# A change to a kernel

A Trainium2 kernel in Tile for eight cores. Each change is traced through the code before it is run; then its result is given, and at the end why.

## The inputs

From the reference program:

~~~python
D_MODEL = 1024
BATCH = 1
SEQ = 1024
DEPTH = 2
N_A_LAYERS = DEPTH // 2
N_B_LAYERS = DEPTH - N_A_LAYERS
A_HEADS = 8
A_HEAD_DIM = 64
A_INNER = A_HEADS * 2 * A_HEAD_DIM
B_HEADS = 16
B_KV_HEADS = 2
B_HEAD_DIM = 64
B_GROUP = B_HEADS // B_KV_HEADS
B_INNER = B_HEADS * B_HEAD_DIM
WINDOW = 128
Q_BLOCK = 128
EPS = 1e-6
ADA_STD = 0.02
kernel_name = "yoco_diffattn_swa_sink_hybrid"
_drawn_inputs = setup_float32
def setup_float32(seed: int = 0) -> dict:
    key = jax.random.key(0)
    ks = iter(jax.random.split(key, 32))
    nrm = lambda shape, std: std * jax.random.normal(next(ks), shape, dtype=jnp.float32)
    gain = lambda shape: 1.0 + nrm(shape, 0.02)
    d = D_MODEL
    kv_width = 2 * B_KV_HEADS * B_HEAD_DIM
    return {
        "x": nrm((BATCH, SEQ, d), 1.0),
        "c": nrm((BATCH, d), 1.0),
        "a_norm_g": gain((N_A_LAYERS, d)),
        "a_ada_w": nrm((N_A_LAYERS, d, 3 * d), ADA_STD),
        "a_ada_b": nrm((N_A_LAYERS, 3 * d), 0.02),
        "a_w_in": nrm((N_A_LAYERS, d, 4 * A_INNER), d ** -0.5),
        "a_q_norm_g": gain((N_A_LAYERS, A_HEAD_DIM)),
        "a_k_norm_g": gain((N_A_LAYERS, A_HEAD_DIM)),
        "a_lambda_q1": nrm((N_A_LAYERS, A_HEAD_DIM), 0.1),
        "a_lambda_k1": nrm((N_A_LAYERS, A_HEAD_DIM), 0.1),
        "a_lambda_q2": nrm((N_A_LAYERS, A_HEAD_DIM), 0.1),
        "a_lambda_k2": nrm((N_A_LAYERS, A_HEAD_DIM), 0.1),
        "a_subln_g": gain((N_A_LAYERS, 2 * A_HEAD_DIM)),
        "a_w_out": nrm((N_A_LAYERS, A_INNER, d), A_INNER ** -0.5),
        "kv_norm_g": gain((d,)),
        "kv_ada_w": nrm((d, 2 * d), ADA_STD),
        "kv_ada_b": nrm((2 * d,), 0.02),
        "w_kv": nrm((d, kv_width), d ** -0.5),
        "kv_k_norm_g": gain((B_HEAD_DIM,)),
        "b_norm_g": gain((N_B_LAYERS, d)),
        "b_ada_w": nrm((N_B_LAYERS, d, 3 * d), ADA_STD),
        "b_ada_b": nrm((N_B_LAYERS, 3 * d), 0.02),
        "b_w_in": nrm((N_B_LAYERS, d, 2 * B_INNER), d ** -0.5),
        "b_q_norm_g": gain((N_B_LAYERS, B_HEAD_DIM)),
        "b_sinks": nrm((N_B_LAYERS, B_HEADS), 0.5),
        "b_w_out": nrm((N_B_LAYERS, B_INNER, d), B_INNER ** -0.5),
    }
def setup_float32(seed=0):
    import zlib
    import numpy as np
    out = dict(_drawn_inputs(seed))
    spreads = {}
    factors = {'a_norm_g': 8.0,
     'a_ada_b': 3.403,
     'a_q_norm_g': 8.0,
     'a_k_norm_g': 8.0,
     'a_lambda_q1': 4.281,
     'a_lambda_k1': 8.0,
     'a_lambda_q2': 8.0,
     'a_subln_g': 8.0,
     'kv_norm_g': 8.0,
     'kv_ada_b': 8.0,
     'kv_k_norm_g': 8.0,
     'b_norm_g': 8.0,
     'b_ada_b': 7.593,
     'b_q_norm_g': 8.0,
     'b_sinks': 6.439}
    for name, (base, spread) in spreads.items():
        noise = np.random.default_rng([zlib.crc32(name.encode()), seed]).standard_normal(out[name].shape)
        drawn = base * np.exp(spread * noise) if base else spread * noise
        out[name] = __import__('jax').numpy.asarray(drawn.astype(out[name].dtype))
    for name, factor in factors.items():
        out[name] = (out[name] * factor).astype(out[name].dtype)
    return out
def setup_inputs():
    return {k: jnp.asarray(v).astype(jnp.bfloat16) for k, v in setup_float32(0).items()}
~~~

## The kernel

This version passes the check below. Parts that the changes do not touch are left out, as marked.

~~~python
from concourse import bass, mybir
from concourse.kernels.custom_comms.mesh import (
    tile_mesh_allgather_device,
    tile_mesh_alltoall_device,
)
from concourse.replica_groups import get_cc_xor_peer_info
F32 = mybir.dt.float32
F16 = mybir.dt.float16
BF = mybir.dt.bfloat16
ALU = mybir.AluOpType
ACT = mybir.ActivationFunctionType
AX = mybir.AxisListType
RG = [list(range(8))]
# ... lines 14 to 24 left out
def kernel(tc, ins, outs):
    nc = tc.nc
    out = outs[0]
    pid = nc.partition_id()
    from contextlib import ExitStack
    es = ExitStack()
    with es:
        const = es.enter_context(tc.sbuf_pool(name="const", bufs=1))
        wts = es.enter_context(tc.sbuf_pool(name="wts", bufs=1))
        ps_cm = tc.psum_pool(name="psa", bufs=1)
        ps = ps_cm.__enter__()
        early_cm = tc.sbuf_pool(name="early", bufs=1)
        early = early_cm.__enter__()
        E = mybir.EngineType
        sync_dep = mybir.DependencyInfo(mybir.DependencyClass.Sync, mybir.DependencyReason.DATA)
        crow = early.tile([8, 128], BF, name="crow")
        x_own = const.tile([128, 1024], BF, name="x_own")
        wada_a = early.tile([128, 8, 384], BF, name="wada_a", tag="wada")
        w_in = wts.tile([128, 8, 512], BF, name="w_in")
        def ld_win(j):
            return nc.sync.dma_start(
                out=w_in[:, :, j * 128:(j + 1) * 128],
                in_=ins["a_w_in"][0, :, bass.ds(pid * 128 + j * 1024, 128)].rearrange("(k p) c -> p k c", p=128),
# ... lines 48 to 57 stand in the diff
                              in_=ins["a_ada_w"][0, k0 * 128:k0 * 128 + 512, :].rearrange("(k p) c -> p k c", p=128))
# ... lines 59 to 65 stand in the diff
        def load_vectors(dst, parts):
            for lo, hi, src in parts:
                nc.gpsimd.dma_start(out=dst[lo:hi, :], in_=src.rearrange("(a p) -> a p", p=128))
        def load_small():
            o = 0
            for nm, n in (("a_q_norm_g", 64), ("a_k_norm_g", 64), ("a_lambda_q1", 64), ("a_lambda_q2", 64),
                          ("a_lambda_k1", 64), ("a_lambda_k2", 64), ("a_subln_g", 128),
                          ("kv_k_norm_g", 64), ("b_q_norm_g", 64), ("b_sinks", 16)):
                src = ins[nm]
                src = src[:].unsqueeze(0) if len(src.shape) == 1 else src[0:1, :]
                nc.gpsimd.dma_start(out=srow[0:1, o:o + n], in_=src)
                o += n
        def late_loads(after):
            def ld(out, in_):
                d = nc.sync.dma_start(out=out, in_=in_)
                tc.add_manual_dep(d.ins, after.ins.name, sync_dep, reason="pace loads behind the first exchange")
            wada_b = early.tile([128, 8, 640], BF, name="wada_b", tag="wada")
# ... lines 83 to 89 stand in the diff
            ld(w_oa[:], ins["a_w_out"][0].rearrange("(k p) c -> p k c", p=128))
            ld(w_kv[:], ins["w_kv"][:, :].rearrange("(k p) c -> p k c", p=128))
            for j in range(2):
                ld(w_bi[:, :, j * 1024:(j + 1) * 1024],
                   ins["b_w_in"][0, :, j * 1024:(j + 1) * 1024].rearrange("(k p) c -> p k c", p=128))
            return wada_b, w_oa, w_kv, w_bi
# ... lines 96 to 99 left out
        load_vectors(vrow, ((8, 11, ins["a_ada_b"][0, :]), (0, 8, ins["a_norm_g"][0, :])))
        nh = const.tile([128, 128], F32, name="nh")
        nc.vector.memset(nh[:], -0.5)
        dm = early.tile([128, 512], BF, name="dm")
        nc.vector.memset(dm[:], 0.0)
        idb = const.tile([128, 128], BF, name="idb")
        nc.vector.tensor_copy(out=idb[:], in_=idf[:])
        idh = const.tile([128, 128], F16, name="idh")
        nc.vector.tensor_copy(out=idh[:], in_=idf[:])
        ones_b = const.tile([128, 128], BF, name="ones_b")
# ... lines 110 to 112 left out
        ones_h = const.tile([128, 128], F16, name="ones_h")
        nc.vector.memset(ones_h[:], 1.0)
        def warm(n):
            wm = ps.tile([128, 1024], F32, name="wm", tag="s", bufs=2)
            for _ in range(n):
                nc.tensor.matmul(wm[:, 0:512], lhsT=idb[:], rhs=dm[:], start=True, stop=True)
        def rsq(dst, ss, n, width, eps=EPS):
            tmp = const.tile([128, width], F32, name="rsq_tmp", tag=f"rsq{width}", bufs=2)
            nc.gpsimd.tensor_scalar(out=tmp[:], in0=ss, scalar1=1.0 / n, scalar2=eps, op0=ALU.mult, op1=ALU.add)
            return nc.gpsimd.tensor_tensor(out=dst, in0=tmp[:], in1=nh[:, 0:width], op=ALU.pow)
        vps = ps.tile([128, 8], BF, name="vps", tag="tr", bufs=3)
        nc.tensor.transpose(vps[:], crow[:], idb[0:8, 0:8])
# ... lines 125 to 127 left out
        nc.scalar.activation(out=cth[:], in_=cv[:], func=ACT.Tanh, scale=0.5)
        sc = const.tile([128, 8], F32, name="sc")
        nc.vector.scalar_tensor_tensor(out=sc[:], in0=cth[:], scalar=1.0, in1=cv[:], op0=ALU.add, op1=ALU.mult)
        nc.vector.tensor_scalar(out=sc[:], in0=sc[:], scalar1=0.5, scalar2=None, op0=ALU.mult)
        schl = const.tile([128, 8, 2], F16, name="schl")
# ... lines 133 to 142 left out
        flag = const.tile([128, 1], F32, name="flag")
        nc.vector.tensor_copy(out=slope[:], in_=tbl[:, bass.ds(pid, 1)])
        nc.vector.tensor_copy(out=flag[:], in_=tbl[:, bass.ds(pid + 8, 1)])
        junk = early.tile([128, 1024], BF, name="junk")
        ssx = const.tile([128, 1], F32, name="ssx")
        nc.scalar.activation(out=junk[:], in_=x_own[:], func=ACT.Square, accum_out=ssx[:])
        def columns(rows, n, name):
            vp = ps.tile([128, n], BF, name="vp", tag="tr", bufs=3)
            nc.tensor.transpose(vp[:], rows[0:n, :], idb[0:n, 0:n])
# ... lines 152 to 155 left out
        def gate_diags(vec24, name):
            dg = const.tile([128, 8, 128], F16, name=name, tag="dg")
            for k in range(8):
                nc.scalar.activation(out=dg[:, k, :], in_=idf[:], func=ACT.Copy, scale=vec24[:, 16 + k:17 + k])
            return dg
        def gate_rows(dg, dst, tag, bufs):
            for hf in range(2):
                gp = ps.tile([128, 512], F32, name="gp", tag=tag, bufs=bufs)
                nc.tensor.matmul(gp[:], lhsT=ones_h[:], rhs=dg[:, hf * 4:hf * 4 + 4, :].rearrange("p a b -> p (a b)"),
                                 start=True, stop=True)
                nc.scalar.copy(out=dst[:, hf * 512:(hf + 1) * 512], in_=gp[:])
        gate_a = const.tile([128, 1024], F16, name="gate_a")
        gate_b = const.tile([128, 1024], F16, name="gate_b")
        def ada(w, nv, bias, name, extra=0):
            pt = ps.tile([128, nv, 2], F32, name=f"adaps_{name}", tag="tr", bufs=3)
            for v in range(nv):
                for k in range(8):
                    nc.tensor.matmul(pt[:, v, :], lhsT=w[:, k, v * 128:(v + 1) * 128], rhs=schl[:, k, :],
                                     start=(k == 0), stop=(k == 7))
            mine = const.tile([128, nv + extra], F32, name=f"mine_{name}")
            nc.vector.tensor_reduce(out=mine[:, 0:nv], in_=pt[:], axis=AX.X, op=ALU.add)
            last = nc.vector.tensor_tensor(out=mine[:, 0:nv], in0=mine[:, 0:nv], in1=bias, op=ALU.add)
            ev = const.tile([128, 8, nv + extra], F32, name=f"every_{name}")
# ... lines 179 to 185 stand in the diff
        nc.gpsimd.iota(nd[:], pattern=[[1, 256]], base=-128, channel_multiplier=-1,
                       allow_small_or_imprecise_dtypes=True)
        nc.gpsimd.affine_select(out=nd[:], in_=nd[:], pattern=[[-1, 256]], base=128, channel_multiplier=1,
# ... lines 189 to 195 stand in the diff
        nc.gpsimd.iota(biasA[:], pattern=[[1, 1024]], base=-896, channel_multiplier=-1,
                       allow_small_or_imprecise_dtypes=True)
        nc.gpsimd.affine_select(out=biasA[:], in_=biasA[:], pattern=[[-1, 1024]], base=896, channel_multiplier=1,
                                compare_op=ALU.is_ge, fill=-1.0e30)
        warm(6)
        adaA = const.tile([128, 24], F32, name="adaA")
        nc.vector.tensor_copy(out=adaA[:].rearrange("p (r f) -> p r f", r=8), in_=evA[:, :, 0:3])
        gs = const.tile([128, 8], F32, name="gs")
        nc.vector.scalar_tensor_tensor(out=gs[:], in0=adaA[:, 8:16], scalar=1.0, in1=vec[:, 0:8],
                                       op0=ALU.add, op1=ALU.mult)
        shl = const.tile([128, 8, 2], F16, name="shl")
        nc.vector.tensor_copy(out=shl[:, :, 0], in_=adaA[:, 0:8])
        nc.vector.tensor_tensor(out=shl[:, :, 1], in0=adaA[:, 0:8], in1=shl[:, :, 0], op=ALU.subtract)
        whi = wts.tile([128, 8, 512], F16, name="whi")
        wlo = wts.tile([128, 8, 256], F16, name="wlo")
        sW = const.tile([128, 512], F32, name="sW")
        srw = const.tile([2, 512], F32, name="srw")
        def shift_mm(c):
            sps = ps.tile([2, 256], F32, name="sps", tag="tr", bufs=3)
            for k in range(8):
                nc.tensor.matmul(sps[:], lhsT=shl[:, k, :], rhs=w_in[:, k, c], start=(k == 0), stop=(k == 7))
            return sps
        def shift_bc(c):
            sbp = ps.tile([128, 256], F32, name="sbp", tag="tr", bufs=3)
            nc.tensor.matmul(sbp[:], lhsT=ones_f[:], rhs=srw[:, c], start=True, stop=True)
# ... lines 221 to 261 stand in the diff
        def post1(t):
            pq = pqs[t]
            rx = evA[:, t, 3:4]
            qk = work.tile([128, 256], F32, name="qk", bufs=3)
            nc.vector.scalar_tensor_tensor(out=qk[:], in0=pq[:, 0:256], scalar=rx, in1=sW[:, 0:256],
                                           op0=ALU.mult, op1=ALU.add)
            sq = work.tile([128, 256], F32, name="sq", bufs=3)
            nc.gpsimd.tensor_tensor(out=sq[:], in0=qk[:], in1=qk[:], op=ALU.mult)
            quv[t] = qk, sq
        def post1v(t):
            qk, sq = quv[t]
            rx = evA[:, t, 3:4]
            pq = pqs.pop(t)
            nc.vector.scalar_tensor_tensor(out=vz[:, t, :], in0=pq[:, 256:512], scalar=rx,
                                           in1=sW[:, 256:512], op0=ALU.mult, op1=ALU.add)
            th = work.tile([128, 128], F32, name="th", bufs=3)
            nc.scalar.activation(out=th[:], in_=vz[:, t, 128:256], func=ACT.Tanh, scale=0.5)
            zz = work.tile([128, 128], F32, name="zz", bufs=3)
            quv[t] = qk, sq, th, zz
        def post2(t):
            qk, sq, th, zz = quv[t]
            ssq = work.tile([128, 4], F32, name="ssq", bufs=2)
            nc.vector.tensor_reduce(out=ssq[:], in_=sq[:].rearrange("p (a b) -> p a b", a=4), axis=AX.X, op=ALU.add)
            rq = work.tile([128, 4], F32, name="rq", bufs=2)
            rsq(rq[:], ssq[:], 64.0, 4)
            nc.gpsimd.tensor_tensor(out=zz[:], in0=vz[:, t, 128:256], in1=gsub[:], op=ALU.mult)
            quv[t] = qk, rq, th, zz
        def post3(t):
            qk, rq, th, zz = quv.pop(t)
            qn = work.tile([128, 256], F32, name="qn", bufs=2)
            nc.vector.tensor_tensor(out=qn[:, 0:128].rearrange("p (a b) -> p a b", a=2),
                                    in0=qk[:, 0:128].rearrange("p (a b) -> p a b", a=2),
                                    in1=rq[:, 0:2].unsqueeze(2).to_broadcast([128, 2, 64]), op=ALU.mult)
            for s in range(2, 4):
                c = slice(s * 64, (s + 1) * 64)
# ... lines 297 to 307 stand in the diff
            blk = blks.pop(t)
            tq = ps.tile([128, 4, 128], F16, name="tq", tag="tr", bufs=3)
            for b in range(4):
                nc.tensor.transpose(tq[:, b, :], blk[:, b, :], idh[:])
            nc.scalar.copy(out=qkT[:, :, tok], in_=tq[:])
        def scores(t):
            tok = slice(t * 128, (t + 1) * 128)
            L = 128 * (t + 1)
            sp = [ps.tile([128, 1024], F32, name="sp", tag="s", bufs=2) for _ in range(2)]
            for c0 in range(0, L, 512):
                c1 = min(L, c0 + 512)
                for i, (a, b) in enumerate(((0, 1), (0, 3), (2, 1))):
                    for s in range(2):
                        rows = slice(64 * s, 64 * s + 64)
                        nc.tensor.matmul(sp[s][:, c0:c1], lhsT=qkT[rows, a, tok], rhs=qkT[rows, b, c0:c1],
                                         start=(i == 0), stop=(i == 2))
            return sp
        def soften(t, sp):
            L = 128 * (t + 1)
            off = 1024 - L
            S = [work.tile([128, 1024], F32, name="S", bufs=4) for _ in range(2)]
# ... lines 329 to 331 left out
            for s in range(2):
                nc.vector.tensor_tensor_reduce(
                    out=S[s][:, 0:L], in0=sp[s][:, 0:L], in1=biasA[:, off:1024], scale=-1.0,
                    scalar=3.0e38, op0=ALU.add, op1=ALU.min, accum_out=nm[:, s:s + 1])
                ee = work.tile([128, 1024], BF, name="ee", bufs=4)
                nc.scalar.activation(out=ee[:, 0:L], in_=S[s][:, 0:L], func=ACT.Exp, scale=-1.0,
                                     bias=nm[:, s:s + 1], accum_out=rs[:, s:s + 1])
                e.append(ee)
            return e, rs
        def weights(e, rs):
            rc = work.tile([128, 2], F32, name="rc", bufs=3)
            nc.vector.reciprocal(out=rc[:], in_=rs[:])
            nc.vector.tensor_tensor(out=rc[:], in0=rc[:], in1=cf[:], op=ALU.mult)
            dgs = work.tile([128, 2, 128], F16, name="dgs", bufs=3)
            for s in range(2):
                nc.vector.tensor_scalar(out=dgs[:, s, :], in0=idh[:], scalar1=rc[:, s:s + 1], scalar2=None, op0=ALU.mult)
            return e, dgs
        def attend(t, e, dgs):
            aT = work.tile([128, 8, 128], BF, name="aT", bufs=3)
            for b0 in range(0, t + 1, 4):
                b1 = min(t + 1, b0 + 4)
                ta = ps.tile([128, 4, 128], F32, name="ta", tag="tr", bufs=3)
# ... lines 354 to 357 left out
                cp = nc.vector.tensor_copy if t >= 5 and b0 else nc.scalar.copy
                cp(out=aT[:, b0:b1, :], in_=ta[:, 0:b1 - b0, :])
            return aT
        def attend_v(t, aT):
            po = ps.tile([128, 128], F32, name="po", tag="tr", bufs=3)
# ... lines 363 to 370 left out
        def attend_n(t, po, ro):
            o2 = work.tile([128, 128], F16, name="o2", bufs=3)
            nc.vector.scalar_tensor_tensor(out=o2[:], in0=po[:], scalar=ro[:, 0:1], in1=z_sb[:, t, :],
                                           op0=ALU.mult, op1=ALU.mult)
            return o2
        def attend_o(t, o2):
# ... lines 377 to 383 stand in the diff
                nc.vector.tensor_scalar(out=whi[:, k, 0:256], in0=w_in[:, k, 0:256], scalar1=gs[:, k:k + 1],
# ... lines 385 to 398 stand in the diff
                nc.vector.tensor_scalar(out=whi[:, k, 256:512], in0=w_in[:, k, 256:512], scalar1=gs[:, k:k + 1],
                                        scalar2=None, op0=ALU.mult)
            else:
# ... lines 402 to 410 stand in the diff
            bp = ps.tile([128, 512], F32, name="bp", tag="s", bufs=2)
            nc.tensor.matmul(bp[:, 0:hi - lo], lhsT=ones_b[0:1, :], rhs=srow[0:1, lo:hi], start=True, stop=True)
            nc.vector.tensor_copy(out=bc[:, lo:hi], in_=bp[:, 0:hi - lo])
        gA = const.tile([128, 64], F32, name="gA")
        nc.vector.scalar_tensor_tensor(out=gA[:], in0=bc[:, 0:64], scalar=0.125, in1=bc[:, 64:128],
                                       op0=ALU.mult, op1=ALU.mult)
        gsub = const.tile([128, 128], F32, name="gsub")
# ... lines 418 to 424 stand in the diff
            st[n] = soften(order[n], st[n])
        def norms(n):
            st[n] = weights(*st[n])
        def diag(n):
            at[n] = attend(order[n], *st.pop(n))
        def value(n):
            pv[n] = attend_v(order[n], at.pop(n))
        def gated(n):
            ot[n] = attend_n(order[n], *pv.pop(n))
        def flip(n):
            attend_o(order[n], ot.pop(n))
# ... lines 436 to 442 stand in the diff
                soft(j - 4)
            post3(j - 1)
            if 0 <= j - 4:
                norms(j - 4)
            if 0 <= j - 5:
                value(j - 5)
            if 0 <= j - 2:
                project_t(j - 2)
            if 0 <= j - 6:
# ... lines 452 to 459 stand in the diff
                lamt = const.tile([128, 2, 64], F32, name="lamt")
                nc.vector.tensor_tensor(out=lamt[:], in0=bc[:, 128:256].rearrange("p (a b) -> p a b", a=2),
                                        in1=bc[:, 256:384].rearrange("p (a b) -> p a b", a=2), op=ALU.mult)
                lams = const.tile([128, 2], F32, name="lams")
                nc.vector.tensor_reduce(out=lams[:], in_=lamt[:], axis=AX.X, op=ALU.add)
# ... lines 465 to 467 left out
                nc.vector.scalar_tensor_tensor(out=lam[:], in0=lame[:, 0:1], scalar=0.2, in1=lame[:, 1:2],
                                               op0=ALU.add, op1=ALU.subtract)
                lab = const.tile([128, 1], F32, name="lab")
                nc.vector.scalar_tensor_tensor(out=lab[:], in0=lam[:], scalar=-1.0, in1=lam[:], op0=ALU.mult, op1=ALU.max)
# ... lines 472 to 474 left out
                nc.vector.scalar_tensor_tensor(out=cf[:, 1:2], in0=lam[:], scalar=-1.0, in1=cf[:, 0:1],
                                               op0=ALU.mult, op1=ALU.mult)
                epsA = const.tile([128, 1], F32, name="epsA")
                nc.vector.scalar_tensor_tensor(out=epsA[:], in0=cf[:, 0:1], scalar=EPS, in1=cf[:, 0:1],
                                               op0=ALU.mult, op1=ALU.mult)
                sinkb = bc[:, 640:656]
                nsink = const.tile([128, 16], F32, name="nsink")
                nc.vector.tensor_scalar(out=nsink[:], in0=sinkb, scalar1=-1.0, scalar2=None, op0=ALU.mult)
                nc.vector.tensor_scalar(out=biasA[:], in0=biasA[:], scalar1=slope[:, 0:1], scalar2=None, op0=ALU.mult)
                dgA = gate_diags(adaA, "dgA")
            if j == 2:
                gate_rows(dgA, gate_a, "tr", 3)
                gB = const.tile([128, 64], F32, name="gB")
# ... lines 488 to 493 stand in the diff
                score(j - 3)
            if j == 4:
                mB, evB, _ = ada(wada_b, 5, vec2[:, 16:21], "b")
            if j == 6:
                tile_mesh_allgather_device(tc, evB[:], mB[:], "R p f -> S p R f", replica_groups=RG)
# ... lines 499 to 533 left out
        kvv = const.tile([128, 16], F32, name="kvv")
        nc.vector.tensor_copy(out=kvv[:].rearrange("p (r f) -> p r f", r=8), in_=evB[:, :, 0:2])
        bvv = const.tile([128, 24], F32, name="bvv")
        nc.vector.tensor_copy(out=bvv[:].rearrange("p (r f) -> p r f", r=8), in_=evB[:, :, 2:5])
        gkv = const.tile([128, 8], F32, name="gkv")
        nc.vector.scalar_tensor_tensor(out=gkv[:], in0=kvv[:, 8:16], scalar=1.0, in1=vec2[:, 0:8],
                                       op0=ALU.add, op1=ALU.mult)
        gb = const.tile([128, 8], F32, name="gb")
        nc.vector.scalar_tensor_tensor(out=gb[:], in0=bvv[:, 8:16], scalar=1.0, in1=vec2[:, 8:16],
                                       op0=ALU.add, op1=ALU.mult)
# ... lines 544 to 546 left out
        ps = es.enter_context(tc.psum_pool(name="psb", bufs=1, reuse_waits="tile"))
        work = es.enter_context(tc.sbuf_pool(name="workb", bufs=1, reuse_waits="tile"))
        def mm(name, shape=(128, 512)):
            return ps.tile(list(shape), F32, name=name, tag="mm", bufs=3)
        oA = work.tile([128, 8, 128], F16, name="oA")
        tile_mesh_alltoall_device(tc, oA[:], oT[:], "R p S f -> S p R f", replica_groups=RG)
        dgB = gate_diags(bvv, "dgB")
        gate_rows(dgB, gate_b, "tr", 2)
        kprev = work.tile([128, 3, 128], F16, name="kprev")
        nc.gpsimd.memset(kprev[:], 0.0)
# ... lines 557 to 559 left out
        wm = ps.tile([128, 512], F32, name="wm2", tag="s", bufs=3)
        for _ in range(6):
            nc.tensor.matmul(wm[:], lhsT=idh[:], rhs=whi[:, 0, :], start=True, stop=True)
        h_tok = work.tile([128, 1024], F32, name="h_tok")
        hss = work.tile([128, 4], F32, name="hss")
        for qd in range(4):
            cs = slice(qd * 256, (qd + 1) * 256)
            hp = mm("hp")
# ... lines 568 to 572 left out
            nc.vector.tensor_tensor(out=ht[:], in0=hp[:, 0:256], in1=gate_a[:, cs], op=ALU.mult)
            nc.vector.tensor_tensor(out=h_tok[:, cs], in0=ht[:], in1=x_own[:, cs], op=ALU.add)
            hj = work.tile([128, 256], BF, name="hj", bufs=2)
            nc.scalar.activation(out=hj[:], in_=h_tok[:, cs], func=ACT.Square, accum_out=hss[:, qd:qd + 1])
        w_ob = work.tile([128, 8, 1024], BF, name="w_ob")
        wl = nc.sync.dma_start(out=w_ob[:], in_=ins["b_w_out"][0].rearrange("(k p) c -> p k c", p=128))
        tc.add_manual_dep(wl.ins, got_oa.ins.name, sync_dep, reason="keep the exchange ahead of the load")
        hs1 = work.tile([128, 1], F32, name="hs1")
        nc.vector.tensor_reduce(out=hs1[:], in_=hss[:], axis=AX.X, op=ALU.add)
        rh = work.tile([128, 1], F32, name="rh")
        rsq(rh[:], hs1[:], 1024.0, 1)
        hn = work.tile([128, 1024], F16, name="hn")
        ukv = work.tile([128, 8, 128], F16, name="ukv")
        ub = work.tile([128, 8, 128], F16, name="ub")
        tn = [ps.tile([128, 4, 128], F16, name="tn", tag="tr", bufs=2) for _ in range(2)]
        for hf in range(2):
            cs = slice(hf * 512, (hf + 1) * 512)
# ... lines 590 to 600 stand in the diff
        qps = []
        def q_mm(hf):
            qp = mm("qp")
            for k in range(8):
                nc.tensor.matmul(qp[:], lhsT=ub[:, k, :], rhs=w_bi[:, k, hf * 512:(hf + 1) * 512],
                                 start=(k == 0), stop=(k == 7))
            qps.append(qp)
        q_mm(0)
        kcur = work.tile([128, 3, 128], F16, name="kcur")
# ... lines 610 to 612 left out
            nc.scalar.activation(out=kj[:], in_=kp[:, g * 64:(g + 1) * 64], func=ACT.Square, accum_out=kss[:, g:g + 1])
        nc.scalar.copy(out=kcur[:, 2, :], in_=kp[:, 128:256])
        kr = work.tile([128, 2], F32, name="kr")
        rsq(kr[:], kss[:], 64.0, 2)
        kd = work.tile([128, 2, 2, 64], F16, name="kd")
        for g in range(2):
# ... lines 619 to 642 stand in the diff
            sqq = work.tile([128, 512], F32, name="sqq", bufs=2)
            nc.scalar.activation(out=sqq[:], in_=qps[hf][:], func=ACT.Square)
            qss = work.tile([128, 8], F32, name="qss", bufs=2)
            nc.vector.tensor_reduce(out=qss[:], in_=sqq[:].rearrange("p (a b) -> p a b", a=8), axis=AX.X, op=ALU.add)
            qr = work.tile([128, 8], F32, name="qr", bufs=2)
            rsq(qr[:], qss[:], 64.0, 8)
            nc.vector.tensor_tensor(out=qr[:], in0=qr[:], in1=isl[:, hf * 8:hf * 8 + 8], op=ALU.mult)
            qh = work.tile([128, 8, 64], F16, name="qh", bufs=2)
            nc.vector.tensor_tensor(out=qh[:], in0=qps[hf][:].rearrange("p (a b) -> p a b", a=8),
                                    in1=qr[:].unsqueeze(2).to_broadcast([128, 8, 64]), op=ALU.mult)
            qhs.append(qh)
        def q_turn(hf):
            tqb = ps.tile([128, 4, 128], F16, name="tqb", tag="tr", bufs=2)
# ... lines 656 to 661 stand in the diff
            for k in range(8):
                nc.tensor.matmul(zp[:], lhsT=ub[:, k, :], rhs=w_bi[:, k, 1024 + hf * 512:1024 + (hf + 1) * 512],
                                 start=(k == 0), stop=(k == 7))
            zt = work.tile([128, 512], F32, name="zt", bufs=2)
# ... lines 666 to 676 stand in the diff
        ofin = work.tile([128, 1024], F16, name="ofin")
        ofT = work.tile([128, 8, 128], F16, name="ofT")
# ... lines 679 to 685 stand in the diff
            for b, src in ((0, kprev), (1, kcur)):
                for i in range(2):
                    rows = slice(i * 64, i * 64 + 64)
                    nc.tensor.matmul(sps[i][:, b * 128:(b + 1) * 128], lhsT=qT[rows, p, :], rhs=src[rows, g, :],
                                     start=True, stop=True)
            ebs[p] = []
            for i in range(2):
                h = 2 * p + i
                Sb = work.tile([128, 256], F32, name="Sb", bufs=4)
                nc.vector.tensor_tensor_reduce(out=Sb[:], in0=sps[i][:, 0:256], in1=nd[:],
                                               scale=-(2.0 ** (-8.0 * (h + 1) / 16)),
                                               scalar=nsink[:, h:h + 1], op0=ALU.add, op1=ALU.min,
                                               accum_out=nmb[:, h:h + 1])
                eb = work.tile([128, 256], F16, name="eb", bufs=6)
                nc.scalar.activation(out=eb[:], in_=Sb[:], func=ACT.Exp, scale=-1.0, bias=nmb[:, h:h + 1],
                                     accum_out=lb[:, h:h + 1])
                ebs[p].append(eb)
        def b_turn(p):
            tp = ps.tile([128, 4, 128], F16, name="tpb", tag="tr", bufs=2)
            for i, eb in enumerate(ebs.pop(p)):
                for b in range(2):
                    nc.tensor.transpose(tp[:, 2 * i + b, :], eb[:, b * 128:(b + 1) * 128], idh[:])
            pT = work.tile([128, 4, 128], F16, name="pT", bufs=3)
            cp = nc.scalar.copy if p % 3 == 2 else nc.vector.tensor_copy
            cp(out=pT[:], in_=tp[:])
            pts[p] = pT
        def b_value(p):
            g = p // 4
            pT = pts.pop(p)
            for i in range(2):
                c = (2 * p + i) % 8 * 64
                for b, src in ((0, kprev), (1, kcur)):
                    nc.tensor.matmul(ob[g][:, c:c + 64], lhsT=pT[:, 2 * i + b, :], rhs=src[:, 2, g * 64:(g + 1) * 64],
                                     start=(b == 0), stop=(b == 1))
        rl = work.tile([128, 16], F32, name="rl")
        def b_finish(p0, p1):
            hs = slice(2 * p0, 2 * p1)
# ... lines 723 to 725 left out
            cs = slice(p0 * 128, p1 * 128)
            es_ = work.tile([128, n], F32, name="es_", tag=f"es{n}", bufs=2)
            nc.vector.tensor_tensor(out=es_[:], in0=nmb[:, hs], in1=sinkb[:, hs], op=ALU.add)
            nc.scalar.activation(out=es_[:], in_=es_[:], func=ACT.Exp)
            nc.vector.tensor_tensor(out=rl[:, hs], in0=lb[:, hs], in1=es_[:], op=ALU.add)
            nc.vector.reciprocal(out=rl[:, hs], in_=rl[:, hs])
            on = work.tile([128, n, 64], F32, name="on", tag=f"on{n}", bufs=2)
            nc.vector.scalar_tensor_tensor(out=on[:], in0=ob[g][:, c0:c0 + 64 * n].rearrange("p (a b) -> p a b", a=n),
                                           scalar=0.5, in1=rl[:, hs].unsqueeze(2).to_broadcast([128, n, 64]),
                                           op0=ALU.mult, op1=ALU.mult)
            nc.vector.tensor_tensor(out=ofin[:, cs], in0=on[:].rearrange("p a b -> p (a b)"),
                                    in1=zsb[:, cs], op=ALU.mult)
        def b_flip(p0, p1):
            tf = ps.tile([128, 4, 128], F16, name="tf", tag="tr", bufs=2)
            for j in range(p0, p1):
                nc.tensor.transpose(tf[:, j - p0, :], ofin[:, j * 128:(j + 1) * 128], idh[:])
            nc.scalar.copy(out=ofT[:, p0:p1, :], in_=tf[:, 0:p1 - p0, :])
        def b_out(hf, k0, k1):
            if k0 == 0:
                yps.append(mm("yp"))
            for k in range(k0, k1):
                nc.tensor.matmul(yps[hf][:], lhsT=ofT[:, k, :], rhs=w_ob[:, k, hf * 512:(hf + 1) * 512],
                                 start=(k == 0), stop=(k == 7))
        def b_store(hf):
            for qd in (2 * hf, 2 * hf + 1):
                c = (qd % 2) * 256
                cs = slice(qd * 256, (qd + 1) * 256)
                yt = work.tile([128, 256], F32, name="yt", bufs=2)
                nc.vector.tensor_tensor(out=yt[:], in0=yps[hf][:, c:c + 256], in1=gate_b[:, cs], op=ALU.mult)
                nc.vector.tensor_tensor(out=y[:, qd, :], in0=yt[:], in1=h_tok[:, cs], op=ALU.add)
        for p in range(8 + 2):
            if p < 8:
                b_scores(p)
            if 0 <= p - 1 < 8:
# ... lines 760 to 765 stand in the diff
                b_flip(0, 4)
                b_out(0, 0, 4)
            if p == 8:
                b_finish(4, 6)
                b_out(1, 0, 4)
        b_flip(4, 6)
# ... lines 772 to 779 left out
        with tc.collective(replica_groups=RG, shared_outs=[w_bi[:, 0:4, :]], sems=4,
                           alternate_barrier_sems=True) as cc:
            for arm in tc.SwitchCoreId([E.Pool], n=128):
                r = arm.logical % 8
                if r:
                    peer = get_cc_xor_peer_info(arm.logical, r)
                    for qd in range(4):
                        cc.remote_dma(yall[:, qd, r, :], y[:, qd, :], remote_sem=cc.sems[qd], pid=peer.peer_pid,
                                      routing_id=peer.peer_routing_id, dma_engine_mask=peer.peer_dma_mask)
                else:
                    cc.wait_entry_barrier(synchronizes=[])
                    for qd in range(4):
                        n = sum(get_cc_xor_peer_info(arm.logical ^ k, k).peer_dma_mask.bit_count() for k in range(1, 8))
                        cc.wait_inc(cc.sems[qd], n, acquire=[yall[:, qd]])
        for qd in range(4):
            cs = slice(qd * 256, (qd + 1) * 256)
# ... lines 796 to 798 left out
~~~

## The check

Each version is built for the chip and then run in the instruction-level simulator with its race detector on. The run must end, and the outputs must be finite and agree with the reference within bounds. A version can fail by a data race, a semaphore race, a deadlock, NaN or inf, wrong values, a read of memory that it has not written, or a refusal by the build. The simulator fills memory that was never written with NaN and refuses most reads of bytes that still belong to an earlier tile. Tile gives a tile its slot at its first write; tiles of one tag take their slots in the order in which the code first writes them, while other ready work may be reordered; a deadlock over slots is found when the kernel is built.

## Change 1, to the kernel above

~~~diff
--- before.py
+++ after.py
@@ -48,10 +48,6 @@
             )
         front = tc.manual_schedule(engines={E.SP, E.PE, E.DVE, E.Activation, E.Pool})
         front.__enter__()
-        x_sb = {}
-        def ld_x(t):
-            x_sb[t] = early.tile([128, 1024], BF, name="x_sb", bufs=5)
-            return nc.sync.dma_start(out=x_sb[t][:], in_=ins["x"][0, t * 128:(t + 1) * 128, :])
         nc.scalar.dma_start(out=crow[:], in_=ins["c"][0, :].rearrange("(a p) -> a p", p=128))
         for k0 in (0, 4):
             nc.sync.dma_start(out=wada_a[:, k0:k0 + 4, :],
@@ -59,7 +55,6 @@
         nc.sync.dma_start(out=x_own[:], in_=ins["x"][0, bass.ds(pid * 128, 128), :])
         ld_win(0)
         ld_win(1)
-        ld_x(0)
         vrow = early.tile([12, 128], BF, name="vrow")
         vrow2 = early.tile([21, 128], BF, name="vrow2")
         srow = early.tile([1, 656], BF, name="srow")
@@ -83,7 +78,7 @@
             w_oa = wts.tile([128, 8, 1024], BF, name="w_oa")
             w_kv = wts.tile([128, 8, 256], BF, name="w_kv")
             w_bi = wts.tile([128, 8, 2048], BF, name="w_bi")
-            for d in [ld_win(2), ld_win(3)] + [ld_x(t) for t in range(1, 8)]:
+            for d in [ld_win(2), ld_win(3)]:
                 tc.add_manual_dep(d.ins, after.ins.name, sync_dep, reason="pace loads behind the first exchange")
             ld(wada_b[:, :, 0:256], ins["kv_ada_w"][:, :].rearrange("(k p) c -> p k c", p=128))
             ld(wada_b[:, :, 256:640], ins["b_ada_w"][0].rearrange("(k p) c -> p k c", p=128))
@@ -179,7 +174,18 @@
             return mine, ev, last
         mA, evA, mA_i = ada(wada_a, 3, vec[:, 8:11], "a", 1)
         mA_i = rsq(mA[:, 3:4], ssx[:], 1024.0, 1)
-        tile_mesh_allgather_device(tc, evA[:], mA[:], "R p f -> S p R f", replica_groups=RG)
+        xTo = early.tile([128, 8, 128], BF, name="xTo")
+        xp = ps.tile([128, 8, 128], BF, name="xp", tag="tr", bufs=3)
+        for k in range(8):
+            nc.tensor.transpose(xp[:, k, :], x_own[:, k * 128:(k + 1) * 128], idb[:])
+        nc.vector.tensor_copy(out=xTo[:], in_=xp[:])
+        xT = const.tile([128, 8, 1024], BF, name="xT")
+        with tc.collective(replica_groups=RG, shared_outs=[evA[:], xT[:]], sems=2) as cc:
+            n0 = cc.remote_dma_broadcast_einops(evA[:], mA[:], remote_sem=cc.sems[0], repeat="R p f -> S p R f")
+            n1 = cc.remote_dma_broadcast_einops(xT[:], xTo[:].rearrange("p a b -> p (a b)"), remote_sem=cc.sems[1],
+                                                repeat="R p f -> S p R f")
+            cc.wait_inc(cc.sems[0], n0, acquire=[evA[:]])
+            cc.wait_inc(cc.sems[1], n1, acquire=[xT[:]])
         wada_b, w_oa, w_kv, w_bi = late_loads(mA_i)
         load_small()
         nd = const.tile([128, 256], F32, name="nd")
@@ -189,7 +195,6 @@
                                 compare_op=ALU.is_ge, fill=-1.0e30)
         nc.gpsimd.affine_select(out=nd[:], in_=nd[:], pattern=[[1, 256]], base=-1, channel_multiplier=-1,
                                 compare_op=ALU.is_ge, fill=-1.0e30)
-        nc.vector.tensor_scalar(out=nd[:, 0:128], in0=nd[:, 0:128], scalar1=flag[:, 0:1], scalar2=None, op0=ALU.add)
         load_vectors(vrow2, ((0, 8, ins["kv_norm_g"][:]), (8, 16, ins["b_norm_g"][0, :]),
                              (16, 18, ins["kv_ada_b"][:]), (18, 21, ins["b_ada_b"][0, :])))
         biasA = const.tile([128, 1024], F32, name="biasA")
@@ -221,41 +226,32 @@
             nc.scalar.copy(out=sW[:, c], in_=sbp[:])
         work_cm = tc.sbuf_pool(name="worka", bufs=1)
         work = work_cm.__enter__()
-        xT = const.tile([128, 8, 1024], BF, name="xT")
         qkT = work.tile([128, 4, 1024], F16, name="qkT")
         vz = work.tile([128, 8, 256], F16, name="vz")
         z_sb = work.tile([128, 8, 128], F32, name="z_sb")
         oT = const.tile([128, 8, 128], F16, name="oT")
-        def turn(t):
-            turn_copy(t, turn_mm(t))
-        def turn_mm(t):
-            tp = ps.tile([128, 8, 128], BF, name="xtp", tag="tr", bufs=3)
-            for k in range(8):
-                nc.tensor.transpose(tp[:, k, :], x_sb[t][:, k * 128:(k + 1) * 128], idb[:])
-            return tp
-        def turn_copy(t, tp):
-            nc.vector.tensor_copy(out=xT[:, 0:4, t * 128:(t + 1) * 128], in_=tp[:, 0:4, :])
-            nc.scalar.copy(out=xT[:, 4:8, t * 128:(t + 1) * 128], in_=tp[:, 4:8, :])
         pqs = {}
         def project_mm(t):
-            tok = slice(t * 128, (t + 1) * 128)
             if t in (1, 3):
                 pq = ps.tile([128, 1024], F32, name="pqs", tag="s", bufs=2)
             else:
                 pq = ps.tile([128, 512], F32, name="pq", tag="mm", bufs=1)
             pqs[t] = pq
             for k in range(8):
-                nc.tensor.matmul(pq[:, 0:512], lhsT=xT[:, k, tok], rhs=whi[:, k, :], start=(k == 0), stop=False)
-                nc.tensor.matmul(pq[:, 0:256], lhsT=xT[:, k, tok], rhs=wlo[:, k, :], start=False, stop=(k == 7))
-        def first_qk():
-            pqs[0] = pq = ps.tile([128, 512], F32, name="pq", tag="mm", bufs=1)
+                nc.tensor.matmul(pq[:, 0:512], lhsT=xT[:, t, k * 128:(k + 1) * 128], rhs=whi[:, k, :], start=(k == 0), stop=False)
+                nc.tensor.matmul(pq[:, 0:256], lhsT=xT[:, t, k * 128:(k + 1) * 128], rhs=wlo[:, k, :], start=False, stop=(k == 7))
+        def first_qk(t):
+            if t:
+                pqs[t] = pq = ps.tile([128, 1024], F32, name="pqs", tag="s", bufs=2)
+            else:
+                pqs[t] = pq = ps.tile([128, 512], F32, name="pq", tag="mm", bufs=1)
             for k in range(8):
                 for w in (whi, wlo):
-                    nc.tensor.matmul(pq[:, 0:256], lhsT=xT[:, k, 0:128], rhs=w[:, k, 0:256],
+                    nc.tensor.matmul(pq[:, 0:256], lhsT=xT[:, t, k * 128:(k + 1) * 128], rhs=w[:, k, 0:256],
                                      start=(k == 0 and w is whi), stop=(k == 7 and w is wlo))
-        def first_vz():
+        def first_vz(t):
             for k in range(8):
-                nc.tensor.matmul(pqs[0][:, 256:512], lhsT=xT[:, k, 0:128], rhs=whi[:, k, 256:512],
+                nc.tensor.matmul(pqs[t][:, 256:512], lhsT=xT[:, t, k * 128:(k + 1) * 128], rhs=whi[:, k, 256:512],
                                  start=(k == 0), stop=(k == 7))
         blks = {}
         quv = {}
@@ -297,11 +293,11 @@
                 nc.vector.scalar_tensor_tensor(out=qn[:, c], in0=qk[:, c], scalar=rq[:, s:s + 1], in1=gA[:],
                                                op0=ALU.mult, op1=ALU.mult)
             blk = work.tile([128, 4, 128], F16, name="blk", bufs=3)
-            nc.vector.tensor_copy(out=blk[:, 0:2, :].rearrange("p a b -> p (a b)"), in_=qn[:])
+            nc.scalar.copy(out=blk[:, 0:2, :].rearrange("p a b -> p (a b)"), in_=qn[:])
             nc.vector.tensor_tensor(out=blk[:, 2:4, :].rearrange("p a b -> p (a b)"), in0=qn[:],
                                     in1=blk[:, 0:2, :].rearrange("p a b -> p (a b)"), op=ALU.subtract)
             blks[t] = blk
-            nc.vector.scalar_tensor_tensor(out=z_sb[:, t, :], in0=th[:], scalar=1.0, in1=zz[:],
+            nc.gpsimd.scalar_tensor_tensor(out=z_sb[:, t, :], in0=th[:], scalar=1.0, in1=zz[:],
                                            op0=ALU.add, op1=ALU.mult)
         def project_t(t):
             tok = slice(t * 128, (t + 1) * 128)
@@ -377,7 +373,6 @@
             to = ps.tile([128, 128], F16, name="to", tag="tr", bufs=3)
             nc.tensor.transpose(to[:], o2[:], idh[:])
             nc.scalar.copy(out=oT[:, t, :], in_=to[:])
-        tp0 = turn_mm(0)
         sps_a = shift_mm(slice(0, 256))
         for k in range(8):
             if k % 3 == 2:
@@ -385,14 +380,13 @@
                                         scalar2=None, op0=ALU.mult)
             else:
                 nc.scalar.activation(out=whi[:, k, 0:256], in_=w_in[:, k, 0:256], func=ACT.Copy, scale=gs[:, k:k + 1])
-            if k == 1:
-                turn_copy(0, tp0)
             if k == 4:
                 nc.vector.tensor_copy(out=srw[:, 0:256], in_=sps_a[:])
             nc.vector.scalar_tensor_tensor(out=wlo[:, k, :], in0=w_in[:, k, 0:256], scalar=gs[:, k:k + 1],
                                            in1=whi[:, k, 0:256], op0=ALU.mult, op1=ALU.subtract)
-        first_qk()
+        first_qk(0)
         shift_bc(slice(0, 256))
+        first_qk(1)
         post1(0)
         for k in range(8):
             if k % 2:
@@ -402,9 +396,9 @@
                 nc.scalar.activation(out=whi[:, k, 256:512], in_=w_in[:, k, 256:512], func=ACT.Copy,
                                      scale=gs[:, k:k + 1])
         sps_b = shift_mm(slice(256, 512))
-        first_vz()
+        first_vz(0)
         nc.vector.tensor_copy(out=srw[:, 256:512], in_=sps_b[:])
-        turn(1)
+        first_vz(1)
         shift_bc(slice(256, 512))
         bc = const.tile([128, 656], F32, name="bc")
         for lo, hi in ((0, 512), (512, 656)):
@@ -418,7 +412,6 @@
         nc.vector.tensor_scalar(out=gsub[:], in0=bc[:, 384:512], scalar1=0.4, scalar2=None, op0=ALU.mult)
         post1v(0)
         post2(0)
-        turn(2)
         order = [0, 1, 2, 3, 4, 5, 7, 6]
         st, at, pv, ot = {}, {}, {}, {}
         def soft(n):
@@ -436,7 +429,8 @@
         def score(n):
             st[n] = scores(order[n])
         for j in range(1, 8):
-            project_mm(j)
+            if j > 1:
+                project_mm(j)
             if j > 1:
                 post2(j - 1)
             if 0 <= j - 4:
@@ -452,8 +446,6 @@
                 flip(j - 6)
             post1(j)
             post1v(j)
-            if j + 2 < 8:
-                turn(j + 2)
             if 0 <= j - 5:
                 gated(j - 5)
             if j == 1:
@@ -488,6 +480,7 @@
                 nc.vector.scalar_tensor_tensor(out=gB[:], in0=bc[:, 512:576], scalar=0.125, in1=bc[:, 576:640],
                                                op0=ALU.mult, op1=ALU.mult)
                 vec2 = columns(vrow2, 21, "vec2")
+                nc.vector.tensor_scalar(out=nd[:, 0:128], in0=nd[:, 0:128], scalar1=flag[:, 0:1], scalar2=None, op0=ALU.add)
             if 0 <= j - 4:
                 diag(j - 4)
             if 0 <= j - 3:
@@ -590,11 +583,14 @@
             nc.vector.tensor_scalar(out=hn[:, cs], in0=h_tok[:, cs], scalar1=rh[:, 0:1], scalar2=None, op0=ALU.mult)
         for m in range(8):
             nc.tensor.transpose(tn[m // 4][:, m % 4, :], hn[:, m * 128:(m + 1) * 128], idh[:])
-        for m in range(8):
-            nc.vector.tensor_scalar(out=ukv[:, m, :], in0=tn[m // 4][:, m % 4, :], scalar1=gkv[:, m:m + 1],
-                                    scalar2=kvv[:, m:m + 1], op0=ALU.mult, op1=ALU.add)
-            nc.scalar.activation(out=ub[:, m, :], in_=tn[m // 4][:, m % 4, :], func=ACT.Identity, scale=gb[:, m:m + 1],
-                                 bias=bvv[:, m:m + 1])
+        hnT = work.tile([128, 8, 128], F16, name="hnT")
+        for hf in range(2):
+            nc.vector.tensor_copy(out=hnT[:, hf * 4:hf * 4 + 4, :], in_=tn[hf][:])
+            for m in range(hf * 4, hf * 4 + 4):
+                nc.vector.tensor_scalar(out=ukv[:, m, :], in0=hnT[:, m, :], scalar1=gkv[:, m:m + 1],
+                                        scalar2=kvv[:, m:m + 1], op0=ALU.mult, op1=ALU.add)
+                nc.scalar.activation(out=ub[:, m, :], in_=hnT[:, m, :], func=ACT.Identity, scale=gb[:, m:m + 1],
+                                     bias=bvv[:, m:m + 1])
         kp = mm("kp")
         for k in range(8):
             nc.tensor.matmul(kp[:, 0:256], lhsT=ukv[:, k, :], rhs=w_kv[:, k, :], start=(k == 0), stop=(k == 7))
@@ -619,24 +615,6 @@
             nc.vector.scalar_tensor_tensor(
                 out=kd[:, g, :, :], in0=kp[:, g * 64:(g + 1) * 64].unsqueeze(1).to_broadcast([128, 2, 64]),
                 scalar=kr[:, g:g + 1], in1=gB[:].unsqueeze(1).to_broadcast([128, 2, 64]), op0=ALU.mult, op1=ALU.mult)
-        q_mm(1)
-        tk = ps.tile([128, 2, 128], F16, name="tk", tag="tr", bufs=2)
-        for g in range(2):
-            nc.tensor.transpose(tk[:, g, :], kd[:, g, :, :].rearrange("p a b -> p (a b)"), idh[:])
-        nc.vector.tensor_copy(out=kcur[:, 0:2, :], in_=tk[:])
-        with tc.collective(replica_groups=RG, shared_outs=[kprev[:]], sems=1,
-                           alternate_barrier_sems=True) as cc:
-            for arm in tc.SwitchCoreId([E.Pool], n=128):
-                r = arm.logical % 8
-                if r < 7:
-                    peer = get_cc_xor_peer_info(arm.logical, r ^ (r + 1))
-                    cc.remote_dma(kprev[:], kcur[:], remote_sem=cc.sems[0], pid=peer.peer_pid,
-                                  routing_id=peer.peer_routing_id, dma_engine_mask=peer.peer_dma_mask)
-                else:
-                    cc.wait_entry_barrier(synchronizes=[])
-                if r:
-                    came = get_cc_xor_peer_info(arm.logical ^ r ^ (r - 1), r ^ (r - 1)).peer_dma_mask.bit_count()
-                    cc.wait_inc(cc.sems[0], came, acquire=[kprev[:]])
         qT = work.tile([128, 8, 128], F16, name="qT")
         qhs = []
         def q_norm(hf):
@@ -656,6 +634,25 @@
             for j in range(4):
                 nc.tensor.transpose(tqb[:, j, :], qhs[hf][:, 2 * j:2 * j + 2, :].rearrange("p a b -> p (a b)"), idh[:])
             nc.scalar.copy(out=qT[:, hf * 4:hf * 4 + 4, :], in_=tqb[:])
+        q_norm(0)
+        q_mm(1)
+        tk = ps.tile([128, 2, 128], F16, name="tk", tag="tr", bufs=2)
+        for g in range(2):
+            nc.tensor.transpose(tk[:, g, :], kd[:, g, :, :].rearrange("p a b -> p (a b)"), idh[:])
+        nc.vector.tensor_copy(out=kcur[:, 0:2, :], in_=tk[:])
+        with tc.collective(replica_groups=RG, shared_outs=[kprev[:]], sems=1,
+                           alternate_barrier_sems=True) as cc:
+            for arm in tc.SwitchCoreId([E.Pool], n=128):
+                r = arm.logical % 8
+                if r < 7:
+                    peer = get_cc_xor_peer_info(arm.logical, r ^ (r + 1))
+                    cc.remote_dma(kprev[:], kcur[:], remote_sem=cc.sems[0], pid=peer.peer_pid,
+                                  routing_id=peer.peer_routing_id, dma_engine_mask=peer.peer_dma_mask)
+                else:
+                    cc.wait_entry_barrier(synchronizes=[])
+                if r:
+                    came = get_cc_xor_peer_info(arm.logical ^ r ^ (r - 1), r ^ (r - 1)).peer_dma_mask.bit_count()
+                    cc.wait_inc(cc.sems[0], came, acquire=[kprev[:]])
         zsb = work.tile([128, 1024], F32, name="zsb")
         def z_mm(hf):
             zp = mm("zp")
@@ -666,11 +663,9 @@
             nc.scalar.activation(out=zt[:], in_=zp[:], func=ACT.Tanh, scale=0.5)
             nc.vector.scalar_tensor_tensor(out=zsb[:, hf * 512:(hf + 1) * 512], in0=zt[:], scalar=1.0, in1=zp[:],
                                            op0=ALU.add, op1=ALU.mult)
-        q_norm(0)
         z_mm(0)
         q_norm(1)
         q_turn(0)
-        z_mm(1)
         q_turn(1)
         nmb = work.tile([128, 16], F32, name="nmb")
         lb = work.tile([128, 16], F32, name="lb")
@@ -679,7 +674,6 @@
         y = work.tile([128, 4, 256], BF, name="y")
         yall = w_bi[:, 0:4, :].rearrange("p q (r f) -> p q r f", r=8)
         ebs, pts, yps = {}, {}, []
-        ob = [mm("ob0"), mm("ob1")]
         def b_scores(p):
             g = p // 4
             sps = [ps.tile([128, 512], F32, name="spb", tag="s", bufs=3) for _ in range(2)]
@@ -760,6 +754,11 @@
                 b_turn(p - 1)
             if 0 <= p - 2 < 8:
                 b_value(p - 2)
+            if p == 0:
+                ob = [mm("ob0")]
+            if p == 1:
+                z_mm(1)
+                ob.append(mm("ob1"))
             if p == 6:
                 b_finish(0, 4)
             if p == 7:
~~~

### Trace

1. Hunks in order.
 - x_sb and ld_x go, with the five-slot "x_sb" ring in `early`.
 - late_loads paces only ld_win(2) and ld_win(3).
 - The evA all-gather becomes a written-out collective with two semaphores. It also broadcasts xTo (x_own transposed) into xT, now [128, 8 cores, 1024].
 - The flag add on nd moves to j == 2.
 - turn/turn_mm/turn_copy go; projections read xT[:, t, k*128:(k+1)*128].
 - first_qk/first_vz take t. Token block 1 gets its PSUM in tag "s" before the loop, and project_mm(1) is skipped.
 - post3: the blk copy goes to ScalarE, the z_sb write to GpSimd.
 - hnT is added between tn and ukv/ub.
 - q_norm(0) moves ahead of q_mm(1); the k exchange moves below the q helpers.
 - z_mm(1) and the ob tiles move into the p loop (tag "mm", bufs=3).

2. xT layout. `nc.tensor.transpose(xp[:, k, :], x_own[:, k * 128:(k + 1) * 128], idb[:])` gives xp[p, k, tok] = x[tok, k*128+p]. xp is 8*128*2 = 2048 bytes, one bank, bf16 out of bf16; the transpose rule holds with unit steps and even runs. xTo flattened is [128, 1024]. The broadcast "R p f -> S p R f" puts core R's block at xT[:, R, :], with R=8 and f=1024, matching the tile. x_own is rows pid*128..+128, so block t is token block t. For t=0, k=0 lhsT is xT[:, 0, 0:128]; for t=3, k=5 it is xT[:, 3, 640:768]; for t=7, k=7 it is xT[:, 7, 896:1024]. Each is [128 features, 128 tokens], facing whi[:, k, :] with feature k*128+p. The old index gave the same numbers, so values are kept.

3. Does anything read xT before it lands? The writes are remote; `cc.wait_inc(cc.sems[1], n1, acquire=[xT[:]])` stands before every reader, and the first is first_qk(0). evA has its own semaphore and count n0, so increments of one transfer cannot meet the other's wait. The DMA page of the Trainium skill warns that two DMAs sharing a semaphore can satisfy a wait early; here each has its own. shared_outs names both targets. The inside of remote_dma_broadcast_einops is not printed, so its entry barrier rests on the builder; no printed line contradicts it.

4. Sources. mA columns 0..2 come from ada and column 3 from rsq, both earlier in the code. xTo is written by one DVE copy from xp. x_own is loaded before and idb is already used for vps. No reader of x_sb remains in the printed lines.

5. PSUM "tr" in the front: vps, the columns tiles, the ada tile, xp, then sps and sbp tiles, each evacuated soon after its writes. Pressure falls. Banks: tr 3, s 2*2, mm 1, total 8.

6. PSUM "s" with bufs=2 is the delicate one. pqs[1] is now first written in first_qk(1) and held until post1v(1) in trip j=1. Between them come bp(0,512) and bp(512,656), also tag "s". Do these three need more than two slots? wm is matmul-only and ended earlier. pqs[1] takes one slot; bp0 takes the other, is copied by `nc.vector.tensor_copy(out=bc[:, lo:hi]...)`, and frees it. bp1 then needs a slot while pqs[1] is live. If slots went strictly in turn, bp1 would wait for post1v(1), which stands behind bp1's own copy on DVE: a cycle. The scheduler takes slots from a pool of free ones, so bp1 gets bp0's slot once the copy is done. Closed by the release of bp0, though this is the tightest place of the change.

7. Later "s" use: pqs[3] at j=3 is read by post1v(3) before score(0) takes two slots, as before. At j=1 no "s" tile is created. For "mm" (bufs=1): pqs[0] is read last by post1v(0), before project_mm(2) at j=2. Fine.

8. Accumulation. first_qk(1) writes columns 0:256 with start at k=0/whi and stop at k=7/wlo; 16 matmuls finish before first_vz(1) starts columns 256:512 in that bank. The start clears bits over the bank, but the 0:256 group is complete and keeps its data. In block 0, post1(0) reads the bank before first_vz(0) writes it; bank tracking orders the two engines. Operands: whi[:, k, 0:256] and wlo are complete before first_qk, whi[:, k, 256:512] before first_vz. pqs[1] is popped once, at j=1; `if j > 1: project_mm(j)` avoids a second tile.

9. nd flag add. Writers: iota and two affine_selects on Pool, all earlier in the code; the add runs once at j == 2, over columns 0:128, with flag made earlier. The first reader of nd is b_scores. On masked entries, adding flag to -1e30 or the reverse comes to the same, since the order of fill and add is unchanged.

10. post3 engines. `nc.scalar.copy` writes f16 from f32 SBUF. `nc.gpsimd.scalar_tensor_tensor` takes th and zz, both SBUF f32, with out z_sb in SBUF, so GpSimd's ban on PSUM is met. The Trainium skill does not list this op for GpSimd nor forbid it; some doubt stays. th comes from ScalarE, zz from Pool in post2 of the same trip, so Pool order meets no cycle. Readers in attend_n come trips later. th/zz have three slots; their last use is still post3(j-1).

11. hnT: f16 PSUM read by DVE into f16 SBUF, whole halves; for hf=1, m runs 4..7, matching tn[1][:, 0..3]. tn[0] and tn[1] were written by all eight transposes before. ukv and ub get the same eight columns. 2 KiB is added, small; `early` loses 10 KiB and gains 2 in the front phase.

12. q_norm(0) early: qps[0] exists from q_mm(0); isl is not defined in the moved lines, so its definition, in left-out code, lies above either place. kcur is fully written (0:2 from tk, 2 from kp) before the k exchange. kprev's memset and the counts `came` are unchanged.

13. "mm" in the second phase, in order of first write: kp, qp0, qp1, zp0, zp1 (p=1), ob0 (p=2, b_value(0)), ob1 (p=6, b_value(4)), yp0 (p=7 or later), yp1. kp ends at kd and the kcur copy, so zp0 has a slot; qp0 ends in q_norm(0), so zp1 has one; qp1 ends in q_norm(1), called before the loop, so ob0 has one. zp0 and zp1 end at their zsb writes; ob1 and yp0 take those. yp1 needs ob0 free: b_finish(0, 4) at p=6 precedes b_out(1,...) at p=8. `ob = [mm("ob0")]` is made after tile zp0 but written after zp1; the slot comes with the first write, so no slot is pinned early.

14. Names and values: ob[0] is first used at p=2, ob[1] at p=6, both assigned by p=1. zsb 512:1024 is written at p=1 and first read by b_finish(4, 6) at p=8. z_mm(1) reads w_bi, part of which is the target of the last exchange, through shared_outs; it still precedes that collective in the code, so the dependency on the readers covers it.

15. Weighing: no printed line gives a certain fault. The riskiest access is the remote write into xT, closed by `cc.wait_inc(cc.sems[1], n1, acquire=[xT[:]])`. Remaining doubts, in order: a slot cycle over bp1 against pqs[1], a refusal of the GpSimd op, barrier semaphores of the new collective. The forecast is a pass.

Verdict before the run: it passes the check (chance of passing: 77 in 100).

### Result

The version was refused by the build.

~~~text
ValueError: I-433: Engine Pool is invalid for TensorScalarPtr instruction. Must be DVE. A scalar_tensor_tensor runs only on the Vector engine (DVE), and the compiler refuses the program. Use nc.vector.scalar_tensor_tensor
~~~

## Trying a fix

The build names engine Pool and the instruction TensorScalarPtr, and says that a scalar_tensor_tensor runs only on DVE. One printed line issues that op elsewhere: `nc.gpsimd.scalar_tensor_tensor(out=z_sb[:, t, :], ...)` in `post3`, which the change moved from `nc.vector`. Step 10 left this as a doubt and checked only PSUM access and order. The other printed calls on Pool are `tensor_scalar`, `tensor_tensor`, `iota`, `affine_select` and `memset`; every other printed scalar_tensor_tensor is on `nc.vector`. The repair can compute (th + 1) * zz on an engine that accepts the fused op. Splitting it into an add and a multiply on Pool would add an instruction and an intermediate value, so the one line returns to `nc.vector`, as the message asks. The ScalarE copy of `blk` and the rest of the change stay.

~~~diff
--- before.py
+++ after.py
@@ -298,5 +298,5 @@
                                     in1=blk[:, 0:2, :].rearrange("p a b -> p (a b)"), op=ALU.subtract)
             blks[t] = blk
-            nc.gpsimd.scalar_tensor_tensor(out=z_sb[:, t, :], in0=th[:], scalar=1.0, in1=zz[:],
+            nc.vector.scalar_tensor_tensor(out=z_sb[:, t, :], in0=th[:], scalar=1.0, in1=zz[:],
                                            op0=ALU.add, op1=ALU.mult)
         def project_t(t):
~~~

The only Pool scalar_tensor_tensor in the printed code is gone, and DVE ran this same op with these operands in the passing kernel. No tile, slot or byte is added; th and zz are still produced earlier, by ScalarE and Pool. The refusal came before any run, so it could hide a fault in the new two-semaphore collective, in the slots of tag "s", or in the later z_mm(1). Steps 3, 6 and 13 find these closed, so a pass is likely. Chance of passing: 82 in 100.

The patched version passed the check.

The run confirms that this one line was the only obstacle to the check; the patched version was not run on a chip. The patch cures the fault and gives up only Pool's share of `post3`. The list of Pool calls given before the patch is incomplete: `nc.gpsimd.dma_start` is printed too, in `load_vectors` and `load_small`. Step 3 left the new collective's entry barrier to the builder, so it did not find that closed. No other printed line needs mending.

## Why change 1 failed

The case turns on which engine has the instruction, and that rule comes from the message. Placement, dtypes, slots and ordering play no part: `th`, `zz` and `z_sb` are all SBUF F32 tiles, so the ban on PSUM for GpSimd is kept, yet it does not decide. Before the change the multiply was issued from `nc.vector`, where the instruction exists.

On a chip. The build refuses this version, so no program exists and nothing reaches a chip.

The trace in hindsight. Step 10 went wrong. It tested memory placement and Pool ordering, and then left only "some doubt" about the operation itself. Step 15 ranked that doubt second and forecast a pass. What was assumed is that an operation on legal SBUF operands exists on Pool.

The printed code gave a warning: no unchanged line issues a `scalar_tensor_tensor` from Pool, although Pool does other elementwise work there. That is only a hint; the rule itself is stated by the message.

Step 3 is right that `cc.wait_inc` stands before the readers, but leaves out how it protects them. By default the call executes nothing and only declares a count; the later reads of xT, named in `acquire=`, do the waiting. The slot cycle doubted in step 6 did not occur: the patched version keeps those lines.

Three small slips did not affect the result. Step 1 says that late_loads paces only ld_win(2) and ld_win(3), but its helper `ld` adds the same dependency to the weight loads. Step 10 puts the write of zz in the same trip as post3, but for block 0 `post2(0)` runs before the loop. Step 13 starts its "mm" list at kp and omits the four hp tiles, which are all read before kp is written, because kp depends on h_tok.

To carry over. When a change moves an operation from `nc.vector` to `nc.gpsimd`, check that this very instruction exists on Pool as well as where its operands lie; `scalar_tensor_tensor` does not, and its absence from every other printed Pool call should count as evidence.
